# A change to a kernel

A Trainium2 kernel in Tile. Each change is traced through the code before it is run; then its result is given, and at the end why.

## The inputs

From the reference program:

~~~python
D_MODEL = 1024
BATCH = 1
SEQ = 1024
DEPTH = 1
N_M = 4
HD_M = 128
MW = N_M * HD_M
MLSTM_CHUNK = 128
CONV_W = 5
N_A = 4
HD_A = 64
AW = N_A * 2 * HD_A
D_MIX = MW + AW
Q_BLOCK = 128
REL_BUCKETS = 32
REL_MAX_DIST = 128
D_FF = 4 * D_MODEL
EPS = 1e-6
C_QK_M = 0
C_V_M = 2 * MW
C_O_M = 3 * MW
C_G = 4 * MW
C_Q_A = C_G + 4 * N_M
C_K_A = C_Q_A + AW
C_V_A = C_K_A + AW
D_IN = C_V_A + AW
kernel_name = 'hybrid_mlstm_diffattn_block'
_drawn_inputs = setup_inputs
def setup_inputs(seed: int = 0) -> dict:
    key = jax.random.key(seed)
    ks = jax.random.split(key, 20)
    f32 = jnp.float32
    nrm = lambda k, s, sc: jax.random.normal(k, s, f32) * sc
    forget_base = jnp.array([0.0, 1.0, 0.0, 1.0], f32)[:, None] * jnp.linspace(3.0, 6.0, N_M, dtype=f32)[None, :]
    return {
        'x': nrm(ks[0], (BATCH, SEQ, D_MODEL), 1.0),
        'norm1_g': 1.0 + nrm(ks[1], (DEPTH, D_MODEL), 0.02),
        'w_in': nrm(ks[2], (DEPTH, D_MODEL, D_IN), D_MODEL ** -0.5),
        'conv_w': nrm(ks[3], (DEPTH, CONV_W, 2 * MW), CONV_W ** -0.5),
        'conv_b': nrm(ks[4], (DEPTH, 2 * MW), 0.01),
        'gate_b': forget_base[None] + nrm(ks[5], (DEPTH, 4, N_M), 0.1),
        'mlstm_norm_g': 1.0 + nrm(ks[6], (DEPTH, MW), 0.02),
        'q_norm_g': 1.0 + nrm(ks[7], (DEPTH, HD_A), 0.02),
        'k_norm_g': 1.0 + nrm(ks[8], (DEPTH, HD_A), 0.02),
        'lambdas': nrm(ks[9], (DEPTH, 4, HD_A), 0.1),
        'diff_norm_g': 1.0 + nrm(ks[10], (DEPTH, AW), 0.02),
        'rel_bias': nrm(ks[11], (REL_BUCKETS, N_A), 0.5),
        'w_out': nrm(ks[12], (DEPTH, D_MIX, D_MODEL), D_MIX ** -0.5),
        'norm2_g': 1.0 + nrm(ks[13], (DEPTH, D_MODEL), 0.02),
        'w_ff1': nrm(ks[14], (DEPTH, D_MODEL, D_FF), D_MODEL ** -0.5),
        'w_ff2': nrm(ks[15], (DEPTH, D_FF, D_MODEL), D_FF ** -0.5),
    }
def setup_inputs(seed=0):
    import zlib
    import numpy as np
    out = dict(_drawn_inputs(seed))
    spreads = {}
    factors = {'conv_b': 8.0,
     'mlstm_norm_g': 7.942,
     'q_norm_g': 5.437,
     'k_norm_g': 5.831,
     'lambdas': 5.165,
     'diff_norm_g': 5.466,
     'norm2_g': 3.322}
    for name, (base, spread) in spreads.items():
        noise = np.random.default_rng([zlib.crc32(name.encode()), seed]).standard_normal(out[name].shape)
        drawn = base * np.exp(spread * noise) if base else spread * noise
        out[name] = __import__('jax').numpy.asarray(drawn.astype(out[name].dtype))
    for name, factor in factors.items():
        out[name] = (out[name] * factor).astype(out[name].dtype)
    return out
~~~

## The kernel

This version passes the check below. Parts that the changes do not touch are left out, as marked.

~~~python
import heapq
import math
from contextlib import ExitStack, nullcontext
import concourse.bass as bass
import concourse.tile as tile
from concourse import mybir
from concourse._compat import with_exitstack
from concourse.masks import make_identity
F32 = mybir.dt.float32
F32R = mybir.dt.float32r
AF = mybir.ActivationFunctionType
ALU = mybir.AluOpType
PSUM = bass.MemoryType.PSUM
P = 128
S = 1024
D = 1024
KT = D // P
NC = S // P
NH = 4
HB = 512
EPS = 1e-6
# ... lines 22 to 27 left out
V_G1 = 0
V_CW = 8
# ... lines 30 to 32 left out
V_G2 = 64
V_QG = 72
V_KG = 73
V_GI = 74
V_GF = 75
V_LM = 76
# ... lines 39 to 45 stand in the diff
    sc_dram = tc.dram_tile([64, P], F32, name="sc_dram")
    dec_dram = tc.dram_tile([64, 1], F32, name="dec_dram")
    bt_dram = tc.dram_tile([NH, 2048], F32, name="bt_dram")
    r_dram = tc.dram_tile([NC, P], F32, name="r_dram")
    vm_dram = tc.dram_tile([NC, P, 512], F32, name="vm_dram")
    va_dram = tc.dram_tile([NC, P, 512], F32, name="va_dram")
# ... lines 52 to 60 left out
    ones = const.tile([P, P], F32, name="ones")
    nc.gpsimd.memset(ones, 1.0)
    vecs = const.tile([P, V_LM], F32, name="vecs")
    def vcol(i, n=1):
        return vecs[:, i : i + n]
# ... lines 66 to 69 left out
    mhalf = const.tile([P, 16], F32, name="mhalf")
    def rsqrt(out, x, n):
        return nc.gpsimd.tensor_tensor(out, x, mhalf[:, 0:n], op=ALU.pow)
    mg, dg, g2, nqk, lms, nlam = (cst[:, a:b] for a, b in ((4, 8), (8, 12), (12, 20), (20, 21), (22, 24), (24, 25)))
    def parameters():
        nc.vector.tensor_scalar(mg, vcol(V_MG, 4), 0.5 * math.sqrt(P), None, op0=ALU.mult)
        nc.vector.tensor_scalar(dg, vcol(V_DG, 4), math.sqrt(P) * (1.0 - LAM_INIT), None, op0=ALU.mult)
        nc.vector.tensor_scalar(g2, vcol(V_G2, 8), math.sqrt(D), None, op0=ALU.mult)
        nc.vector.tensor_scalar(nqk, vcol(V_QG), vcol(V_KG), -8.0, op0=ALU.mult, op1=ALU.mult)
        for i in range(2):
            l = lam[:, 128 * i : 128 * i + 64]
            nc.vector.tensor_tensor_reduce(
                l, l, lam[:, 128 * i + 64 : 128 * i + 128], 1.0, 0.0, ALU.mult, ALU.add, lms[:, i : i + 1]
            )
        nc.scalar.activation(lms, lms, AF.Exp)
        nc.vector.tensor_tensor(nlam, lms[:, 1:2], lms[:, 0:1], op=ALU.subtract)
        nc.vector.tensor_scalar(nlam, nlam, -LAM_INIT, None, op0=ALU.add)
# ... lines 87 to 91 left out
    apool = actx.enter_context(tc.tile_pool(reuse_waits="tile", name="apool", bufs=1))
    hhi = [apool.tile([P, S], F32R, name=f"hhi{k}") for k in range(KT)]
    hlo = [apool.tile([P, S], F32R, name=f"hlo{k}") for k in range(KT)]
    rb = apool.tile([P, S], F32, name="rb")
    rcol = apool.tile([P, NC], F32, name="rcol")
    latest = [None]
# ... lines 98 to 104 left out
    def mm3(out, ahi, alo, bhi, blo, start, stop):
        nc.tensor.matmul(out, ahi, bhi, start=start, stop=False)
        nc.tensor.matmul(out, ahi, blo, start=False, stop=False)
        latest[0] = nc.tensor.matmul(out, alo, bhi, start=False, stop=stop).ins
    w2ctx, wctx = ExitStack(), ExitStack()
    wraw = w2ctx.enter_context(tc.tile_pool(reuse_waits="tile", name="wraw", bufs=1))
    for i in range(2):
        wraw.tile([P, 1056], F32, tag="raw", name=f"raw_first{i}", bufs=2)
    wraw.tile([P, 56], F32, name="between")
    wpools, wsize = [], (2176, 2176, 2176, 2048, 2176)
    for name, slots, ctx2 in (("wpool2", (0, 1), w2ctx), ("wpool3", (2, 3, 4), wctx)):
        wpools.append(ctx2.enter_context(tc.tile_pool(reuse_waits="tile", name=name, bufs=1)))
        for i in slots:
            wpools[-1].tile([P, wsize[i]], F32R, tag=f"w{i}", name=f"w_first{i}")
    wturn = [0]
    def w_both(i, name, n=1024):
        w = wpools[0 if i < 2 else 1].tile([P, wsize[i]], F32R, tag=f"w{i}", name=f"w_{name}")
        return w[:, 0:n], w[:, n : 2 * n]
    def w_tiles(name, n=1024):
        i = wturn[0] % (5 if len(wpools) == 2 else 2)
        wturn[0] += 1
        raw = wraw.tile([P, 1056], F32, tag="raw", name=f"raw_{name}", bufs=2)
        return *w_both(i, name, n), raw
    def wstage(name, lo_eng, n=1024):
        hi, lo, raw = w_tiles(name, n)
        def load(src, at, n):
            sl = slice(at, at + n)
            nc.sync.dma_start(raw[:, sl], src[:, sl])
            with issued():
                nc.scalar.activation(hi[:, sl], raw[:, sl], AF.Copy)
            lo_eng.tensor_tensor(lo[:, sl], raw[:, sl], hi[:, sl].bitcast(F32), op=ALU.subtract)
        return hi, lo, load
    def wsplit(src, name, lo_eng=None, n=1024):
        hi, lo, load = wstage(name, lo_eng or nc.gpsimd, n)
        load(src, 0, n)
        return hi[:, 0:n], lo[:, 0:n]
    gctx = ExitStack()
    gp = gctx.enter_context(tc.tile_pool(reuse_waits="tile", name="gates", bufs=1, side="right"))
# ... lines 143 to 216 stand in the diff
    psctxA = ExitStack()
    psA = psctxA.enter_context(tc.tile_pool(reuse_waits="tile", name="psA", bufs=2, space=PSUM))
    pending = []
    rate = [1, 1]
    def step():
        rate[1] += rate[0]
        n = int(rate[1])
        rate[1] -= n
        with tc.issue_after(latest[0]):
            while n > 0 and pending:
                try:
                    next(pending[0])
                    n -= 1
                except StopIteration:
                    pending.pop(0)
# ... lines 232 to 244 left out
    clock, table, made = [0.0], [], []
# ... lines 246 to 255 left out
        whi, wlo = wsplit(src, name)
        p = psA.tile([P, S], F32, tag="pj", name=f"pj_{name}")
        for half in range(2):
# ... lines 259 to 265 left out
    def head_norm(pool, src, z, t, name):
        zt = z
        nc.scalar.activation(zt.rearrange("p (a b) -> p a b", a=src.shape[1]), src, AF.Copy, scale=rcol[:, t : t + 1])
        sq = pool.tile([P, 8, 64], F32, tag="zsq", name=f"zsq{name}{t}", bufs=2)
        nc.scalar.activation(sq.rearrange("p a b -> p (a b)"), zt, AF.Square)
        ss = pool.tile([P, 8], F32, tag="zss", name=f"zss{name}{t}", bufs=2)
        nc.vector.tensor_reduce(ss, sq, axis=mybir.AxisListType.X, op=ALU.add)
        last = nc.vector.tensor_scalar(ss, ss, 64 * EPS, None, op0=ALU.add)
        rsqrt(ss, ss, 8)
        with tc.issue_after(last.ins):
            norm_end()
        z8 = zt.rearrange("p (a b) -> p a b", b=64)
        ends.append(lambda: nc.vector.tensor_tensor(z8, z8, ss[:, :, None].to_broadcast([P, 8, 64]), op=ALU.mult))
    ends = []
    def norm_end():
        if ends:
            ends.pop()()
    def head_turn(pool, tag, bufs, z, g, is_q):
        dst = q_dram if is_q else k_dram
        yield
        if is_q or g == 1:
            yield
        if g == 1 and not is_q:
            yield
        for h in range(NH):
            p = psM.tile([P, HB], F32, tag="sA", name=f"pz{is_q}{g}{h}")
            for t in range(4):
                nc.tensor.transpose(p[:, t * P : (t + 1) * P], z[:, t, h * P : (h + 1) * P], ident)
            tags = tag.split()
            zz = pool.tile([P, 2, HB], F32, tag=tags[h % len(tags)], name=f"zz{is_q}{g}{h}", bufs=bufs).bitcast(F32R)
            if is_q:
                pr = p.rearrange("p (b t) -> p b t", t=P)[:, :, ::-1]
                zv = zz.rearrange("p i (b t) -> p i b t", t=P)
                act(zv[:, 0], pr, AF.Copy, scale=nqk)
                nc.vector.scalar_tensor_tensor(
                    zv[:, 1], pr, nqk, zv[:, 0].bitcast(F32), op0=ALU.mult, op1=ALU.subtract
                )
            else:
                act(zz[:, 0], p, AF.Copy)
                nc.vector.tensor_tensor(zz[:, 1], p, zz[:, 0].bitcast(F32), op=ALU.subtract)
            nc.scalar.dma_start(dst[h][g], zz.bitcast(F32))
            yield
# ... lines 308 to 361 stand in the diff
            nc.tensor.transpose(pt[0:64, i * P : (i + 1) * P], gt[:, i].rearrange("p r c -> p (r c)"), ident)
        it = gp.tile([64, P], F32, name="it")
        ft = gp.tile([64, P], F32, name="ft")
        nc.vector.tensor_scalar(it, pt[0:64, 0:P], vecs[0:64, V_GI : V_GI + 1], None, op0=ALU.add)
        nc.vector.tensor_scalar(ft, pt[0:64, P : 2 * P], vecs[0:64, V_GF : V_GF + 1], None, op0=ALU.add)
        w = gp.tile([64, P], F32, name="w")
        nc.scalar.activation(w, ft, AF.Abs)
        nc.scalar.activation(w, w, AF.Exp, scale=-1.0)
# ... lines 370 to 395 left out
        for (rows, _), at in zip(dirs, (P - 1, 0)):
# ... lines 397 to 426 left out
        ends = gp.tile([64, 3], F32, name="ends")
# ... lines 428 to 436 left out
        for (rows, _), at in zip(dirs, (P - 1, 0)):
# ... lines 438 to 445 left out
        nc.scalar.activation(fl, fl, AF.Exp, bias=lnk[0:64, :], scale=-1.0)
        yield
        yield
        pt = psM.tile([P, HB], F32, tag="sA", name="pt")
        for i, (src, dst) in enumerate(((u, ucol), (ws, wcol), (fl, fcol))):
# ... lines 451 to 487 stand in the diff
    pad = mpool.tile([P, S + 4], F32, name="pad")
    nc.gpsimd.memset(pad[:, 0:2], 0.0)
    nc.gpsimd.memset(pad[:, S + 2 : S + 4], 0.0)
    E = mybir.EngineType
    order = ExitStack()
    order.enter_context(tc.manual_schedule(engines={E.PE, E.DVE, E.Activation, E.Pool}))
# ... lines 494 to 505 left out
    W, PJ = {}, {4: pj0}
# ... lines 507 to 512 left out
    W[0], W[1] = ahead[1], ahead[2]
    def w_room(x):
        W[x] = w_tiles(f"c{x}" if x < 8 else f"va{x - 8}")
        nc.sync.dma_start(W[x][2][:, 0:1024], w_c[x] if x < 8 else w_va[x - 8])
    def w_hi(x):
        hi, _, raw = W[x]
        act(hi[:, 0:1024], raw[:, 0:1024], AF.Copy)
    def w_lo(x):
        hi, lo, raw = W[x]
# ... lines 522 to 533 left out
        raw = wraw.tile([P, 1056], F32, tag="raw", name=f"raw_o{h}", bufs=2)
        hi, lo = w_both(h, f"o{h}")
# ... lines 536 to 538 left out
        hi, _, raw = gate_w[h][0]
        act(hi[:, 0:1024], raw[:, 0:1024], AF.Copy)
    def g_lo(h):
        hi, lo, raw = gate_w[h][0]
# ... lines 543 to 564 left out
    def mlstm(h, q, k, at):
# ... lines 566 to 569 left out
        def values():
            V["va"] = va = mpool.tile([P, NC, 129], F32, tag="va", name=f"va{h}", bufs=2)
            nc.gpsimd.memset(va[:, :, 128:129], 1.0)
            nc.sync.dma_start(va[:, :, 0:128], vm_dram[:, :, h * P : (h + 1) * P].rearrange("c p v -> p c v"))
        def load(g):
            V["e", g] = mpool.tile([P, 2, HB], F32, tag="e", name=f"e{h}{g}", bufs=2)
            V["qs", g] = mpool.tile([P, 2, HB], F32, tag="qs", name=f"qs{h}{g}", bufs=2)
            for src, dst in ((m_dram, V["e", g]), (sc_dram, V["qs", g])):
                nc.sync.dma_start(
                    dst,
                    bass.AP(
                        tensor=src.tensor, offset=src.offset + (h * 8 + 4 * g) * P,
                        ap=[[0, P], [32 * P, 2], [1, HB]],
                    ),
                )
# ... lines 585 to 707 left out
            piece(f"S{g}", scores, g)
            piece(f"U{g}", scaled, g)
        for c in range(NC):
            piece(f"T{c}", sums, c)
        for g in range(2):
            piece(f"N{g}", divide, g)
# ... lines 714 to 719 stand in the diff
    for h in range(NH):
        q = conv(h, h, end_at[h], "Q")
        k = conv(h, 4 + h, end_at[4 + h], "K")
        mlstm(h, q, k, max(end_at[h], end_at[4 + h]))
    def va_done(t, p):
        vt = z1[:, t % 4]
        nc.scalar.activation(vt, p, AF.Copy, scale=rcol[:, t : t + 1])
        nc.scalar.dma_start(va_dram[t], vt)
    def rows(tp):
        p = psA.tile([P, S], F32, tag="pj", name=f"pva{tp}")
        last = tp == NC // 2 - 1
        turn = [(j, k, range(3)) for k in range(KT) for j in range(2)]
        if tp == 0:
            turn = []
# ... lines 734 to 737 left out
        elif not last:
            turn = [(j, k, range(3)) for j in range(2) for k in range(KT)]
        n = 0
        for j, k, some in turn:
            t = 2 * tp + j
            tt = slice(t * P, (t + 1) * P)
            o = (k % 2) * HB
            whi, wlo = [x[:, o : o + HB] for x in W[8 + k // 2][:2]]
# ... lines 746 to 757 left out
        PJ[x] = p = psA.tile([P, S], F32, tag="pj", name=f"pj_c{x}")
        for half in range(2):
# ... lines 760 to 781 left out
    tpool = bctx.enter_context(tc.tile_pool(reuse_waits="tile", name="tpool", bufs=1, side="right"))
# ... lines 783 to 785 left out
    spool = spctx.enter_context(tc.tile_pool(reuse_waits="tile", name="spool", bufs=1))
    psctx = ExitStack()
    psB = psctx.enter_context(tc.tile_pool(reuse_waits="tile", name="psB", bufs=1, space=PSUM))
    for tag, bufs in (("pl", 2), ("pav", 1), ("pw", 1)):
# ... lines 790 to 793 left out
    for half in range(2):
# ... lines 795 to 801 left out
        h, half, hd = it.h, it.half, it.head
# ... lines 803 to 809 left out
        nc.sync.dma_start(hd.toe, bass.AP(tensor=bt_dram.tensor, offset=bt_dram.offset + first, ap=[[1, P], [1, NTOE]]))
    def att_load_v(it):
        h, half, hd = it.h, it.half, it.head
# ... lines 813 to 850 left out
        it.ats[j2] = at = tpool.tile([P, HB], F32, tag="at", name=f"at{it.qb}{it.h}{j2}", bufs=4)
# ... lines 852 to 860 left out
        it.on = tpool.tile([P, P], F32, tag="on", name=f"on{it.qb}{it.h}", bufs=6)
# ... lines 862 to 869 left out
        h, half = items[0].h, items[0].half
# ... lines 871 to 900 left out
    order = ExitStack()
    order.enter_context(tc.manual_schedule(engines={E.PE, E.DVE, E.Activation, E.Pool, E.SP}))
# ... lines 903 to 911 left out
    def split_ahead(tiles, src, lo_eng, t, pre, floor=-99.0):
        T = {}
        def room():
            T[0] = tiles()
            nc.sync.dma_start(T[0][2][:, 0:1024], src)
        def hi():
            act(T[0][0][:, 0:1024], T[0][2][:, 0:1024], AF.Copy)
        def lo():
            h, l, raw = T[0]
            lo_eng.tensor_tensor(l[:, 0:1024], raw[:, 0:1024], h[:, 0:1024].bitcast(F32), op=ALU.subtract)
# ... lines 922 to 926 left out
    def gate_pieces():
        w_at = [A["PF"] + 4 * h * A["PS"] for h in range(NH)]
        for h in range(NH):
            T = gate_w[h] if h < 2 else split_ahead(lambda h=h: w_tiles(f"o{h}"), w_c[8 + h], nc.gpsimd, w_at[h], "P")
# ... lines 931 to 933 left out
        sl = slice(g * HB, (g + 1) * HB)
# ... lines 935 to 942 left out
        def room():
            V["mf"] = spool.tile([P, HB], F32, tag="mf", name=f"mfo{h}{g}")
            nc.sync.dma_start(V["mf"], mf_dram[h][g])
# ... lines 946 to 963 left out
    def swap():
# ... lines 965 to 968 left out
        ypool = ctx.enter_context(tc.tile_pool(reuse_waits="tile", name="ypool", bufs=1))
# ... lines 970 to 972 left out
        opool = cctx.enter_context(tc.tile_pool(reuse_waits="tile", name="opool", bufs=1))
# ... lines 974 to 976 left out
    def w_out(n, half=0):
        raw = opool.tile([P, 1024], F32, tag="raw", name=f"raw_wo{half}{n}", bufs=2)
        hi = opool.tile([P, 1024], F32R, tag="woh", name=f"hi_wo{half}{n}", bufs=3)
        return hi, opool.tile([P, 1024], F32R, tag="wol", name=f"lo_wo{half}{n}", bufs=3), raw
    def first_half():
        sl = slice(0, HB)
        for n in range(KT):
            t = A["OF"] + 2 * n * A["OS"]
            T = split_ahead(lambda n=n: w_out(n), w_o[n], nc.gpsimd, t, "O")
# ... lines 986 to 1000 left out
            V["sq"] = acc[0] if n == 0 else opool.tile([P, HB], F32, tag="ysq", name=f"ysq0{n}", bufs=1)
# ... lines 1002 to 1005 left out
                nc.vector.tensor_tensor(acc[0], acc[0], V["sq"], op=ALU.add)
# ... lines 1007 to 1041 left out
        hi, lo, _ = V["w"][0]
# ... lines 1043 to 1053 left out
        V["sq"] = acc[1] if n == 0 else opool.tile([P, HB], F32, tag="ysq", name=f"ysq1{n}", bufs=1)
# ... lines 1055 to 1058 left out
            nc.vector.tensor_tensor(acc[1], acc[1], V["sq"], op=ALU.add)
# ... lines 1060 to 1066 left out
    ends = {0: 3.75, 1: 4.0}
    for n in range(2, KT):
        parts_at[n] = ((2 * n, 0, 4), (2 * n + 1, 4, 8))
        ends[n] = 2 * n + 2.0
# ... lines 1071 to 1075 left out
        for p, first, end in parts_at[n]:
# ... lines 1077 to 1087 left out
    tpool.tile([P, 88], F32, name="above")
    bctx.close()
    mctx2, fctx = ExitStack(), ExitStack()
    mpool2 = mctx2.enter_context(tc.tile_pool(reuse_waits="tile", name="mpool2", bufs=1, side="right"))
    y1pool = mctx2.enter_context(tc.tile_pool(reuse_waits="tile", name="y1pool", bufs=1, side="right"))
    xctx = ExitStack()
    xpool = xctx.enter_context(tc.tile_pool(reuse_waits="tile", name="xpool", bufs=1, side="right"))
    yq.append([y1pool.tile([P, 2, HB], F32, tag=f"y1_{j}", name=f"y1_{j}") for j in range(KT // 2)])
    y.append([yq[1][n // 2][:, n % 2] for n in range(KT)])
    def parts(pool, name, shape, tag=None, bufs=1):
        return [pool.tile(shape, F32R, tag=f"{tag or name}{x}", name=f"{name}{x}", bufs=bufs) for x in "hl"]
    def cut_hi(dst, src, idx=slice(None)):
        nc.scalar.activation(dst[0][idx], src, AF.Copy)
    def cut_lo(dst, src, idx=slice(None)):
        nc.vector.tensor_tensor(dst[1][idx], src, dst[0][idx].bitcast(F32), op=ALU.subtract)
# ... lines 1103 to 1124 left out
    def block(k, l):
        return [yq[l][2 * k], yq[l][2 * k + 1]]
# ... lines 1127 to 1129 left out
    psF = ctx.enter_context(tc.tile_pool(reuse_waits="tile", name="psF", bufs=1, space=PSUM))
# ... lines 1131 to 1145 left out
    x2pool = fctx.enter_context(tc.tile_pool(reuse_waits="tile", name="x2pool", bufs=1))
    xf |= {i: parts(x2pool, f"x{i}", [P, 4, HB]) for i in (3, 6, 5, 7, 4)}
    order = ctx.enter_context(ExitStack())
# ... lines 1149 to 1155 left out
    table = []
    def when(t, f, *args):
        table.append((t + moved.get(len(table), 0.0), len(table), f, args))
    bank = {}
    def product(p, wf, wi, i, start, stop):
        for k in range(4):
            kt = slice(k * P, (k + 1) * P)
            wh, wl = (x[wi][:, kt] for x in wf)
            xh, xl = (x[:, k] for x in xf[i])
            go = start and k == 0
            nc.tensor.matmul(p, wh, xh, start=go, stop=False, skip_group_check=True)
            nc.tensor.matmul(p, wh, xl, start=False, stop=False, skip_group_check=True)
            nc.tensor.matmul(p, wl, xh, start=False, stop=stop and k == 3, skip_group_check=True)
# ... lines 1169 to 1172 left out
        bank[c, x] = psF.tile([P, HB], F32, tag=f"q{q}", name=f"m{c}_{x}")
        return bank[c, x]
    at = lambda i: (slice(None), i)
    ops = {
        1: lambda c: product(psum(c, 0), w_a(c), at(0), 1, True, True),
        2: lambda c: product(bank[c, 0], w_a(c), at(1), 2, False, True),
        6: lambda c: product(psum(c, 1), wb, at(0), 6, True, True),
        5: lambda c: product(psum(c, 2), we, at(1), 5, True, True),
        7: lambda c: product(psum(c, 3), we, at(0), 7, True, True),
# ... lines 1182 to 1194 left out
        last = (1, 6, 2, 5, 7, 3, 4)
# ... lines 1196 to 1200 left out
    t1, tv, tw, sq1, sq2, gs1, gs2 = {}, {}, {}, {}, {}, {}, {}
    sub, add = ALU.subtract, ALU.add
    def mlp_tile(tag, c, bufs=1):
        return mpool2.tile([P, HB], F32, tag=tag, name=f"{tag}_{c}", bufs=bufs)
    def store(i, c, src, eng=nc.sync):
        eng.dma_start(g_dram[i - 1][c // 2][c % 2], src)
    def relu2(t, src=None, to=None):
# ... lines 1208 to 1212 left out
        t1[c] = mlp_tile("x1", c, 2)
# ... lines 1214 to 1223 left out
        t1[c] = mlp_tile("x1", f"b{c}", 2)
# ... lines 1225 to 1283 left out
    parts_of = {
        "a": lambda c: (w_a(c), raw_e[c]),
        "d": lambda c: (wd[c % 2], raw_o[c][:, 1]),
        "u": lambda c: (wb, raw_e[c][:, 0], at(0)),
        "3": lambda c: (wb, raw_e[c][:, 1], at(1)),
        "e": lambda c: (we, raw_o[c]),
# ... lines 1290 to 1369 left out
    NJ = N_PAIR // 2
    steps = [(i, j) for i in (1, 6, 2, 5, 7, 3, 4) for j in range(NJ)]
    step_at = {ij: T2 + 2 * s for s, ij in enumerate(steps)}
    za, zs, zd, zt = [None] * NJ, [None] * NJ, [None] * NJ, {}
    zpools = {}
    def open_za():
        xctx.close()
        zpools["a"] = mctx2.enter_context(tc.tile_pool(reuse_waits="tile", name="zapool", bufs=1, side="right"))
    def open_z():
        fctx.close()
        zpools["z"] = ctx.enter_context(tc.tile_pool(reuse_waits="tile", name="zpool", bufs=1))
    when(ends_at[2, N_PAIR - 1], open_za)
    when(T2, open_z)
    def z_tile(name, tag, bufs=1, pool="z"):
# ... lines 1384 to 1391 left out
        zs[j] = z_load(z_tile(f"zs{j}", f"zs{j}"), j, 1, 0)
# ... lines 1393 to 1395 left out
        zt[i, j] = z_load(z_tile(f"zt{i}_{j}", "zt", 3), j, 0, 1)
# ... lines 1397 to 1451 left out
    def room(d, n, name, tag):
        if n % 2 == 0:
            t = y1pool.tile([P, 2, HB], F32, tag=f"y1_{tag + n // 2}", name=f"{name}{n}")
            d[n], d[n + 1] = t[:, 0], t[:, 1]
# ... lines 1456 to 1526 left out
def kernel(x, norm1_g, w_in, conv_w, conv_b, gate_b, mlstm_norm_g, q_norm_g, k_norm_g, lambdas,
# ... lines 1528 to 1530 left out
    from concourse.bass_utils import run_bass_kernel_spmd
    w = np.asarray(w_in)[0]
    def ctile(m):
        n = m.shape[1] // P
        return np.ascontiguousarray(m.reshape(-1, P, n, P).transpose(2, 1, 0, 3)).reshape(n, P, -1)
# ... lines 1536 to 1543 stand in the diff
    vec[:, V_G1 : V_G1 + 8] = per(norm1_g)
    vec[:, V_CW : V_CW + 40] = np.asarray(conv_w)[0].reshape(5, 8, P).transpose(2, 1, 0).reshape(P, 40)
    vec[:, V_CB : V_CB + 8] = per(conv_b)
    vec[:, V_MG : V_MG + 4] = per(mlstm_norm_g)
    vec[:, V_DG : V_DG + 4] = per(diff_norm_g)
    vec[:, V_G2 : V_G2 + 8] = per(norm2_g)
    vec[:, V_QG] = np.tile(np.asarray(q_norm_g)[0], 2)
    vec[:, V_KG] = np.tile(np.asarray(k_norm_g)[0], 2)
    gb = np.asarray(gate_b)[0].reshape(2, 2, 4)
    vec[0:64, V_GI] = np.repeat(gb[:, 0, :].reshape(8), 8)
    vec[0:64, V_GF] = np.repeat(gb[:, 1, :].reshape(8), 8)
    vec[:, V_LM : V_LM + 256] = np.asarray(lambdas)[0].reshape(1, 256)
    ins = {
# ... lines 1557 to 1566 stand in the diff
        "vec": vec,
        "rel": np.ascontiguousarray(rel_bias),
    }
    nc = bacc.Bacc("TRN2", target_bir_lowering=False, num_devices=1, dynamic_dma_scratch_size=8192)
    arrays, args = {}, []
    for name, a in ins.items():
        arrays[f"in_{name}_dram"] = a
        args.append(nc.dram_tensor(f"in_{name}_dram", a.shape, mybir.dt.from_np(a.dtype), kind="ExternalInput").ap())
# ... lines 1575 to 1580 left out
~~~

## The check

Each version is built for the chip and then run in the instruction-level simulator with its race detector on. The run must end, and the outputs must be finite and agree with the reference within bounds. A version can fail by a data race, a semaphore race, a deadlock, NaN or inf, wrong values, a read of memory that it has not written, or a refusal by the build. The simulator fills memory that was never written with NaN and refuses most reads of bytes that still belong to an earlier tile. Tile gives a tile its slot at its first write; tiles of one tag take their slots in the order in which the code first writes them, while other ready work may be reordered; a deadlock over slots is found when the kernel is built.

## Change 1, to the kernel above

~~~diff
--- before.py
+++ after.py
@@ -39,7 +39,7 @@
 V_N = V_LM + 256
 N_HALF = 528
 @with_exitstack
-def hybrid_block_kernel(ctx: ExitStack, tc: tile.TileContext, xT, xR, w_v, w_kg, w_c, w_va, w_qa, w_o, w_1, w_2, vec, rel, outT):
+def hybrid_block_kernel(ctx: ExitStack, tc: tile.TileContext, xT, xR, w_v, w_k, w_c, w_va, w_qg, w_o, w_1, w_2, vec, rel, outT):
     nc = tc.nc
     const = ctx.enter_context(tc.tile_pool(reuse_waits="tile", name="const", bufs=1))
     m_dram = tc.dram_tile([64, P], F32, name="m_dram")
@@ -143,74 +143,247 @@
     kgctx = ExitStack()
     kgp = kgctx.enter_context(tc.tile_pool(reuse_waits="tile", name="kgp", bufs=1, side="right"))
     sctx = ExitStack()
-    stp = sctx.enter_context(tc.tile_pool(reuse_waits="tile", name="start", bufs=2, side="right"))
-    with tc.tile_pool(reuse_waits="tile", name="ps0", bufs=8, space=PSUM) as ps0:
-        lam = stp.tile([P, 256], F32, name="lam", bufs=1)
-        total = stp.tile([P, NC], F32, name="total", bufs=1)
-        pv = [ps0.tile([P, HB], F32, tag="pv", name=f"pv{t}") for t in range(NC)]
+    stp = sctx.enter_context(tc.tile_pool(reuse_waits="tile", name="start", bufs=1, side="right"))
+    order = ExitStack()
+    order.enter_context(tc.manual_schedule())
+    zs = [kgp.tile([P, 4, HB], F32, tag="z0", name="z0"), None]
+    with tc.tile_pool(reuse_waits="tile", name="ps0", bufs=1, space=PSUM) as ps0:
+        lam = stp.tile([P, 256], F32, name="lam")
+        total = stp.tile([P, NC], F32, name="total")
+        rpad = stp.tile([P, 32], F32, name="rpad")
+        rrow = stp.tile([P, 32], F32, name="rrow")
+        H1, H2 = slice(0, HB), slice(HB, S)
+        sub, add, mult = ALU.subtract, ALU.add, ALU.mult
+        jobs = []
+        def at(t, f, *args):
+            jobs.append((t, len(jobs), f, args))
+        G = 0.682
+        T0 = 5.0
+        def pe(p, i):
+            return T0 + G * (16 * p + i)
+        X = [ps0.tile([P, HB], F32, tag=f"x{t}", name=f"pv{t}") for t in range(4)]
+        Z = [None] * 4
         for _ in range(9):
-            nc.tensor.matmul(pv[0][:, 0:P], ones, ones, start=True, stop=True)
-        xts = {}
-        for k in range(KT):
-            parts = 2 if k < 2 else 1
-            n = S // parts
-            xts[k] = xt = stp.tile([P, S], F32, tag="xt", name=f"xt{k}", bufs=4)
-            if k == 0:
-                whi, wlo, raw_v = w_tiles("v0")
-                nc.scalar.dma_start(raw_v[:, 0:HB], w_v[0][:, 0:HB])
-                nc.scalar.activation(mhalf, ones[:, 0:16], AF.Copy, scale=-0.5)
-                nc.vector.tensor_copy(whi[:, 0:HB], raw_v[:, 0:HB])
-            elif k % 2 == 0:
-                whi, wlo, wload = wstage(f"v{k}", nc.vector)
-                wload(w_v[k // 2], 0, 1024)
-            for i in range(parts):
-                sl = slice(i * n, (i + 1) * n)
-                if k == 0 and i == 0:
-                    nc.sync.dma_start(vecs[:, 0:V_CW], vec[:, 0:V_CW])
-                load = nc.sync.dma_start(xt[:, sl], xT[k][:, sl])
-                nc.scalar.activation(hhi[k][:, sl], xt[:, sl], AF.Copy, scale=vcol(V_G1 + k))
-                last = nc.vector.scalar_tensor_tensor(
-                    hlo[k][:, sl], xt[:, sl], vcol(V_G1 + k), hhi[k][:, sl].bitcast(F32), op0=ALU.mult, op1=ALU.subtract
-                )
-                if k == 0:
-                    h = slice(i * HB, (i + 1) * HB)
-                    if i == 1:
-                        nc.sync.dma_start(raw_v[:, h], w_v[0][:, h])
-                        nc.scalar.activation(whi[:, h], raw_v[:, h], AF.Copy)
-                    nc.vector.tensor_tensor(wlo[:, h], raw_v[:, h], whi[:, h].bitcast(F32), op=ALU.subtract)
-            o = (k % 2) * HB
-            ops = [(hhi[k], whi), (hlo[k], whi), (hhi[k], wlo)]
-            order = [(t, i) for t in range(NC) for i in range(3)]
-            if k == 0:
-                order = [(t, i) for h in range(2) for i in range(3) for t in range(4 * h, 4 * h + 4)]
-            for t, i in order:
-                a, b = ops[i]
-                nc.tensor.matmul(
-                    pv[t], a[:, t * P : (t + 1) * P], b[:, o : o + HB], start=k == 0 and i == 0, stop=k == KT - 1 and i == 2
-                )
-            if k == 2:
-                with tc.issue_after(load.ins):
-                    nc.sync.dma_start(vecs[:, V_CW:], vec[:, V_CW:V_LM])
-                    nc.sync.dma_start(lam, vec[:, V_LM:])
-            if k == 5:
-                with tc.issue_after(last.ins):
-                    parameters()
+            nc.tensor.matmul(X[0][:, 0:P], ones, ones, start=True, stop=True)
+        nc.scalar.activation(mhalf, ones[:, 0:16], AF.Copy, scale=-0.5)
+        def half(tag, name):
+            return stp.tile([P, HB], F32, tag=tag, name=name)
+        def two(tag, name):
+            return [stp.tile([P, 2, HB], F32, tag=f"{tag}{i}", name=f"{name}{i}") for i in range(2)]
+        x12, x21 = ([half(f"{g}{j}", f"xt{g}{j}") for j in range(4)] for g in ("xc", "xb"))
+        x11, x22 = ([x[j // 2][:, j % 2] for j in range(4)] for x in (two("xa", "xta"), two("xd", "xtd")))
+        hs = gp.tile([P, 4, HB], F32, tag="z1", name="hs")
+        hs = [hs[:, j] for j in range(4)]
+        kr = [wraw.tile([P, 1056], F32, tag="raw", name=f"raw_k{i}", bufs=2) for i in range(2)]
+        kr = [kr[j // 2][:, (j % 2) * HB : (j % 2 + 1) * HB] for j in range(4)]
+        k1 = wpools[1].tile([P, wsize[4]], F32, tag="w4", name="raw_k1")
+        k1 = [k1[:, j * HB : (j + 1) * HB] for j in range(4)]
+        v0 = [half(f"v{j}", f"xtv{j}") for j in range(4)]
+        v1 = [None] * 4
+        sb = [stp.tile([P, 2, HB], F32R, tag=f"s{j}", name=f"sums{j}") for j in range(4)]
+        g1 = [vcol(V_G1 + k) for k in range(KT)]
+        def parts_of(k, cols):
+            return hhi[k][:, cols], hlo[k][:, cols]
+        A11 = [parts_of(j, H1) for j in range(4)]
+        A12 = [parts_of(4 + j, H1) for j in range(4)]
+        A21 = [parts_of(j, H2) for j in range(4)]
+        A22 = [parts_of(4 + j, H2) for j in range(4)]
+        SB = [(x[:, 0], x[:, 1]) for x in sb]
+        def pair(slot, name):
+            hi, lo = w_both(slot, name)
+            return [(hi[:, i * HB : (i + 1) * HB], lo[:, i * HB : (i + 1) * HB]) for i in range(2)]
+        W = {}
+        def room(name, i, slot):
+            W.setdefault(name, [None] * 4)[2 * i : 2 * i + 2] = pair(slot, f"{name}_{i}")
+        def src(w, j):
+            return w[j // 2][:, (j % 2) * HB : (j % 2 + 1) * HB]
+        def hi(dst, x, g=None):
+            if g is None:
+                nc.scalar.activation(dst[0], x, AF.Copy)
+            else:
+                nc.scalar.activation(dst[0], x, AF.Copy, scale=g)
+        def lo(dst, x, eng=nc.vector):
+            eng.tensor_tensor(dst[1], x, dst[0].bitcast(F32), op=sub)
+        def lo_g(dst, x, g):
+            nc.vector.scalar_tensor_tensor(dst[1], x, g, dst[0].bitcast(F32), op0=mult, op1=sub)
+        def wlo(name, j, x, eng=nc.vector):
+            lo(W[name][j], x, eng)
+        def whi(name, j, x):
+            hi(W[name][j], x)
+        def vt(out, a, b, op, eng=nc.vector):
+            eng.tensor_tensor(out, a, b, op=op)
+        def mul_add(out, x, g, y, op=add):
+            nc.vector.scalar_tensor_tensor(out, x, g, y, op0=mult, op1=op)
+        def load(dst, s, eng=nc.sync):
+            eng.dma_start(dst, s)
+        def load_v1(i):
+            x = stp.tile([P, 2, HB], F32, tag=f"xd{i}", name=f"xtw{i}")
+            v1[2 * i : 2 * i + 2] = x[:, 0], x[:, 1]
+            load(x.rearrange("p a b -> p (a b)"), w_v[2 + i])
+        load(vecs[:, 0:V_CW], vec[:, 0:V_CW])
+        for j in range(4):
+            load(x11[j], xT[j][:, H1])
+            load(kr[j], src(w_k, j), nc.scalar if j == 0 else nc.sync)
+        for j in range(4):
+            load(x12[j], xT[4 + j][:, H1])
+            load(k1[j], src(w_k[2:], j))
+        for j in range(4):
+            load(x21[j], xT[j][:, H2])
+            load(x22[j], xT[4 + j][:, H2])
+            load(v0[j], src(w_v, j))
+        load(vecs[:, V_CW:], vec[:, V_CW:V_LM])
+        load(lam, vec[:, V_LM:])
+        for i in range(2):
+            at(0, room, "k0", i, i)
+            at(0, room, "k1", i, 2 + i)
+        for j in range(4):
+            t = 3.5 + 1.7 * j
+            at(t, hi, A11[j], x11[j], g1[j])
+            at(t + 0.1, whi, "k0", j, kr[j])
+            at(t + 0.6, lo_g, A11[j], x11[j], g1[j])
+            at(t + 0.7, wlo, "k0", j, kr[j])
+            t = 10.5 + 1.7 * j
+            at(t, hi, A12[j], x12[j], g1[4 + j])
+            at(t + 0.1, whi, "k1", j, k1[j])
+            at(t + 0.6, lo_g, A12[j], x12[j], g1[4 + j])
+            at(t + 0.7, wlo, "k1", j, k1[j])
+        at(16.05, room, "t1", 0, 0)
+        at(16.05, room, "t1", 1, 1)
+        for j in range(4):
+            t = 18.5 + 2.6 * j
+            at(t, hi, (hs[j],), x22[j], g1[4 + j])
+            at(t + 0.5, vt, kr[j], v0[j], kr[j], sub, nc.gpsimd)
+            at(t + 0.6, hi, A22[j], x22[j], g1[4 + j])
+            at(t + 0.8, mul_add, hs[j], x21[j], g1[j], hs[j])
+            at(t + 1.6, hi, SB[j], hs[j])
+            at(t + 1.7, lo_g, A22[j], x22[j], g1[4 + j])
+            at(t + 1.9, whi, "t1", j, kr[j])
+            at(t + 2.3, lo, SB[j], hs[j])
+            at(t + 2.6, wlo, "t1", j, kr[j], nc.gpsimd)
+        d = x21
+        for j in range(4):
+            at(29.0 + 1.4 * j, mul_add, hs[j], x11[j], g1[j], hs[j], sub)
+            at(29.8 + 1.4 * j, hi, A21[j], hs[j])
+            at(30.5 + 1.4 * j, lo, A21[j], hs[j])
+        at(26.95, room, "t2", 0, 2)
+        at(26.95, room, "t2", 1, 3)
+        at(25.0, load_v1, 0)
+        at(30.1, load_v1, 1)
+        for j in range(4):
+            at(31.0 + 1.3 * j, lambda j=j: vt(kr[j], kr[j], v1[j], sub, nc.gpsimd))
+            at(32.6 + 1.5 * j, whi, "t2", j, kr[j])
+            at(33.5 + 1.5 * j, wlo, "t2", j, kr[j])
+        for i in range(2):
+            at(37.7, room, "t3", i, (4, 0)[i])
+        for j in range(4):
+            at(36.0 + 1.3 * j, vt, d[j], x11[j], x21[j], sub, nc.gpsimd)
+            at(41.0 + 1.3 * j, lambda j=j: vt(v0[j], v1[j], v0[j], sub, nc.gpsimd))
+            at(38.5 + 1.4 * j, hi, SB[j], d[j], g1[j])
+            at(39.2 + 1.4 * j, lo_g, SB[j], d[j], g1[j])
+            at(42.2 + 1.4 * j, whi, "t3", j, v0[j])
+            at(46.5 + 1.3 * j, wlo, "t3", j, v0[j], nc.gpsimd)
+            at(44.5 + 0.8 * j, mul_add, x12[j], x12[j], g1[4 + j], hs[j])
+        k1b, x21b = [None] * 4, [None] * 4
+        def load_k1(j):
+            k1b[j] = half(f"v{j}", f"xtk{j}")
+            load(k1b[j], src(w_k[2:], j))
+        def load_x21(j):
+            x21b[j] = half(f"xb{j}", f"xtx{j}")
+            load(x21b[j], xT[j][:, H2])
+        for i in range(2):
+            at((37.8, 48.7)[i], room, "v1", i, 1 + i)
+            at((54.2, 54.2)[i], room, "t4", i, (4, 3)[i])
+        for j in range(4):
+            at(50.5 + 0.1 * j, load_k1, j)
+            at((40.5, 49.0)[j // 2] + 0.8 * (j % 2), lambda j=j: whi("v1", j, v1[j]))
+            at(51.7 + 1.3 * j, lambda j=j: wlo("v1", j, v1[j], nc.gpsimd))
+            at(50.5 + 1.0 * j, hi, A21[j], x12[j])
+            at(51.2 + 1.0 * j, lo, A21[j], x12[j])
+            at(57.0 + 1.3 * j, lambda j=j: vt(kr[j], kr[j], k1b[j], add, nc.gpsimd))
+            at(59.5 + 1.3 * j, whi, "t4", j, kr[j])
+            at(62.2 + 1.3 * j, wlo, "t4", j, kr[j], nc.gpsimd)
+            at(51.0 + 0.1 * j, load_x21, j)
+            at(pe(6, 0) + 0.7 * j, lambda j=j: hi(A21[j], x21b[j], g1[j]))
+            at(pe(6, 0) + 0.7 * j + 0.6, lambda j=j: lo_g(A21[j], x21b[j], g1[j]))
+        def bank(t):
+            Z[t] = ps0.tile([P, HB], F32, tag=f"z{t}", name=f"pvz{t}")
+        def product(out, a, b, j, t, start, stop):
+            tt = slice(t * P, (t + 1) * P)
+            (ah, al), (bh, bl) = a[j], b[j]
+            o = out[t]
+            for n, (x, y) in enumerate(((ah, bh), (ah, bl), (al, bh))):
+                latest[0] = nc.tensor.matmul(
+                    o, x[:, tt], y, start=start and j == 0 and n == 0, stop=stop and j == 3 and n == 2,
+                    skip_group_check=True,
+                ).ins
+        turn = [(i // 4, i % 4) for i in range(8)] + [(2 + m % 2, m // 2) for m in range(8)]
+        plan = (
+            (X, A11, "k0", True, False), (Z, A12, "k1", True, True), (Z, SB, "t1", True, False),
+            (X, A21, "t2", False, False), (X, SB, "t3", False, False), (Z, A21, "v1", False, True),
+            (X, A22, "t4", False, True),
+        )
+        for p, (out, a, b, start, stop) in enumerate(plan):
+            for i, (j, t) in enumerate(turn):
+                if out is Z and start and j == 0:
+                    at(pe(p, i) - 0.001, bank, t)
+                at(pe(p, i), lambda *z: product(z[0], z[1], W[z[2]], *z[3:]), out, a, b, j, t, start, stop)
+        u2 = []
+        def keep(t):
+            if t == 0:
+                u2.append(kgp.tile([P, 4, HB], F32, tag="z1", name="u2"))
+            nc.scalar.activation(u2[0][:, t], X[t], AF.Copy)
+        vr = {}
+        def keep3(t):
+            vr[4 + t] = half(f"xc{t}", f"vr{4 + t}")
+            nc.scalar.activation(vr[4 + t], X[t], AF.Copy)
+        def values(t):
+            if t % 2 == 0:
+                x = stp.tile([P, 2, HB], F32, tag=f"xd{t // 2}", name=f"vr{t}")
+                vr[t], vr[t + 1] = x[:, 0], x[:, 1]
+            nc.vector.tensor_tensor(vr[t], Z[t], u2[0][:, t], op=add)
+        def values_out(t):
+            nc.scalar.activation(vr[t], vr[t], AF.Copy, scale=rcol[:, t : t + 1])
+            nc.scalar.dma_start(vm_dram[t], vr[t])
+        def keys_out(t):
+            if t == 0:
+                zs[1] = kgp.tile([P, 4, HB], F32, tag="z1", name="z1")
+            nc.scalar.activation(zs[1][:, t], X[t], AF.Copy)
+        for t in range(4):
+            e = lambda p, t=t: pe(p, 9.9 + 2 * t) + 0.3
+            at(e(0), lambda t=t: nc.scalar.activation(zs[0][:, t], X[t], AF.Copy))
+            at(e(1), lambda t=t: nc.vector.tensor_tensor(zs[0][:, t], Z[t], zs[0][:, t], op=add))
+            at(e(3), keep, t)
+            at(e(4), keep3, t)
+            at(e(4) + 0.7, lambda t=t: nc.vector.tensor_tensor(vr[4 + t], Z[t], vr[4 + t], op=add))
+            at(e(5), values, t)
+            at(65.5 + 0.8 * t, values_out, 4 + t)
+            at(e(5) + 3.0, values_out, t)
+            at(e(6), keys_out, t)
+        xr = {}
+        def row_load(t):
+            xr[t] = stp.tile([P, 2, HB], F32, tag=f"xa{t % 2}", name=f"xr{t}")
+            load(xr[t].rearrange("p a b -> p (a b)"), xR[t])
+        def row_square(t):
+            nc.scalar.activation(xr[t], xr[t], AF.Square, accum_out=total[:, t : t + 1])
+        def row_factor():
+            nc.vector.tensor_scalar(rcol, total, 1.0 / D, EPS, op0=mult, op1=add)
+            rsqrt(rcol, rcol, NC)
+        def row_turn():
+            nc.vector.tensor_copy(rpad[:, 0:NC], rcol)
+            nc.vector.transpose(rrow, rpad)
+            for g in range(4):
+                nc.gpsimd.dma_start(r_dram[:, 32 * g : 32 * g + 32], rrow[32 * g : 32 * g + NC, :])
+            nc.gpsimd.dma_start(rb, bass.AP(tensor=r_dram.tensor, offset=r_dram.offset, ap=[[0, P], [1, S]]))
+        at(15.0, nc.gpsimd.memset, rpad, 0.0)
+        at(14.0, parameters)
         for t in range(NC):
-            xr = stp.tile([P, S], F32, tag="xt", name=f"xr{t}", bufs=4)
-            nc.gpsimd.dma_start(xr, xR[t])
-            nc.scalar.activation(xr, xr, AF.Square, accum_out=total[:, t : t + 1])
-        nc.vector.tensor_scalar(rcol, total, 1.0 / D, EPS, op0=ALU.mult, op1=ALU.add)
-        rsqrt(rcol, rcol, NC)
-        nc.scalar.dma_start(r_dram.rearrange("c p -> p c"), rcol)
-        nc.sync.dma_start(rb, bass.AP(tensor=r_dram.tensor, offset=r_dram.offset, ap=[[0, P], [1, S]]))
-        vr = [stp.tile([P, S], F32, tag="xt", name=f"vr{i}", bufs=4) for i in range(4)]
-        vr = [vr[t // 2][:, (t % 2) * HB : (t % 2 + 1) * HB] for t in range(NC)]
-        for t in range(NC):
-            if t % 2 == 0:
-                nc.scalar.activation(vr[t], pv[t], AF.Copy, scale=rcol[:, t : t + 1])
-            else:
-                nc.vector.tensor_scalar(vr[t], pv[t], rcol[:, t : t + 1], None, op0=ALU.mult)
-            nc.scalar.dma_start(vm_dram[t], vr[t])
+            at(41.3 + 2.6 * t, row_load, t)
+            at(44.0 + 2.6 * t, row_square, t)
+        at(63.0, row_factor)
+        at(65.5, row_turn)
+        for _, _, f, args in sorted(jobs, key=lambda x: x[:2]):
+            f(*args)
+        order.close()
     sctx.close()
     mctx = ExitStack()
     psM = mctx.enter_context(tc.tile_pool(reuse_waits="tile", name="psM", bufs=2, space=PSUM))
@@ -308,54 +481,38 @@
             if bufs == 2:
                 yield
     def distance_bias():
-        rt = kgp.tile([NH, 32], F32, name="rt")
+        rt = kgp2.tile([NH, 32], F32, name="rt")
         nc.sync.dma_start(rt, rel.rearrange("b h -> h b"))
-        bt = kgp.tile([NH, 2048], F32, name="bt")
+        bt = kgp2.tile([NH, 2048], F32, name="bt")
         nc.vector.memset(bt[:, 2047:2048], 0.0)
         for b, first, end in _buckets():
             nc.vector.tensor_scalar(
                 bt[:, first:end], rt[:, b : b + 1].to_broadcast([NH, end - first]), -1.0, None, op0=ALU.mult
             )
         nc.scalar.dma_start(bt_dram, bt)
-    def key_weights(i):
-        w = w_tiles(f"kg{i}", 1088)
-        raw = w[2][:, 0 : 2 * N_HALF].rearrange("p (i n) -> p i n", i=2)
-        hi, lo = (x.rearrange("p (i n) -> p i n", i=2)[:, :, 544 - N_HALF :] for x in w[:2])
-        nc.sync.dma_start(raw, w_kg[i].rearrange("p (i n) -> p i n", i=2))
+    def key_norm(t):
+        zt = zs[t // 4][:, t % 4]
+        sq = kgp.tile([P, 8, 64], F32, tag="zsq", name=f"zsqk{t}", bufs=2)
+        nc.scalar.activation(sq.rearrange("p a b -> p (a b)"), zt, AF.Square, scale=rcol[:, t : t + 1])
+        ss = kgp.tile([P, 8], F32, tag="zss", name=f"zssk{t}", bufs=2)
+        nc.vector.tensor_reduce(ss, sq, axis=mybir.AxisListType.X, op=ALU.add)
+        last = nc.vector.tensor_scalar(ss, ss, 64 * EPS, None, op0=ALU.add)
+        rsqrt(ss, ss, 8)
+        with tc.issue_after(last.ins):
+            norm_end()
+        z8 = zt.rearrange("p (a b) -> p a b", b=64)
+        def end():
+            nc.vector.tensor_scalar(ss, ss, rcol[:, t : t + 1], None, op0=ALU.mult)
+            nc.vector.tensor_tensor(z8, z8, ss[:, :, None].to_broadcast([P, 8, 64]), op=ALU.mult)
+        ends.append(end)
+    def query_weights(i, slot):
+        hi, lo = (x.rearrange("p (i n) -> p i n", i=2)[:, :, 544 - N_HALF :] for x in w_both(slot, f"qa{i}", 1088))
+        raw = wraw.tile([P, 1056], F32, tag="raw", name=f"raw_qa{i}", bufs=2)
+        raw = raw.rearrange("p (i n) -> p i n", i=2)
+        nc.sync.dma_start(raw, w_qg[i].rearrange("p (i n) -> p i n", i=2))
         nc.scalar.activation(hi, raw, AF.Copy)
         nc.vector.tensor_tensor(lo, raw, hi.bitcast(F32), op=ALU.subtract)
         return hi, lo
-    wkg = [key_weights(i) for i in range(4)]
-    halves = (slice(0, 256), slice(256, N_HALF))
-    gt = gp.tile([P, 2, 8, NC], F32, name="gt")
-    z1 = gp.tile([P, 4, HB], F32, name="z1")
-    zs = [kgp.tile([P, 4, HB], F32, tag="z", name=f"z{i}", bufs=2) for i in range(2)]
-    pkg = {}
-    for t in range(NC):
-        if t < NC - 1:
-            ts = (t,) if t < NC - 2 else (t, t + 1)
-            for a in ts:
-                pkg[a] = psA.tile([P, 2, HB], F32, tag="pj", name=f"pkg{a}")
-            blocks = [(k, t) for k in range(KT)] if len(ts) == 1 else sorted(
-                ((k, a) for k in range(KT) for a in ts), key=lambda x: (x[0] + 1.5 * (x[1] - t), x[1])
-            )
-            for n, (k, a, j) in enumerate((k, a, j) for k, a in blocks for j in range(2)):
-                tt = slice(a * P, (a + 1) * P)
-                hi, lo = wkg[k // 2]
-                mm3(
-                    pkg[a][:, j, 0 : halves[j].stop - halves[j].start], hhi[k][:, tt], hlo[k][:, tt],
-                    hi[:, k % 2, halves[j]], lo[:, k % 2, halves[j]], k == 0, k == KT - 1,
-                )
-                if n % 8 == 7:
-                    step()
-        p = pkg[t]
-        g = p[:, 1, 256:272].rearrange("p (i r) -> p i r", i=2)
-        nc.vector.tensor_scalar(gt[:, :, :, t], g, rcol[:, t : t + 1], None, op0=ALU.mult)
-        head_norm(kgp, p[:, :, 0:256], zs[t // 4][:, t % 4], t, "k")
-        if t == 2:
-            distance_bias()
-        if t == 4:
-            pending.append(head_turn(kgp, "zz", 4, zs[0], 0, False))
     def gates():
         pt = psM.tile([P, HB], F32, tag="sA", name="pgt")
         for i in range(2):
@@ -451,37 +608,54 @@
             nc.tensor.transpose(pt[:, i * 64 : i * 64 + 64], src, ident[0:64, 0:64])
             nc.vector.tensor_copy(dst, pt[:, i * 64 : i * 64 + 64])
         nc.sync.dma_start(decb, bass.AP(tensor=dec_dram.tensor, offset=dec_dram.offset, ap=[[0, P], [1, 64]]))
-    def row_block(src, name, lo_eng, done):
-        w = [wsplit(src[i], f"{name}{i}", lo_eng) for i in range(4)]
-        for tp in range(NC // 2):
-            p = psA.tile([P, S], F32, tag="pj", name=f"p{name}{tp}")
-            last = tp == NC // 2 - 1
-            order = [(j, k) for k in range(KT) for j in range(2)] if last else [(j, k) for j in range(2) for k in range(KT)]
-            for n, (j, k) in enumerate(order):
-                t = 2 * tp + j
-                tt = slice(t * P, (t + 1) * P)
-                o = (k % 2) * HB
+    zz2ctx = ExitStack()
+    kgp2 = zz2ctx.enter_context(tc.tile_pool(reuse_waits="tile", name="kgp2", bufs=1, side="right"))
+    wqg = [query_weights(i, slot) for i, slot in enumerate((0, 1, 2, 4))]
+    wturn[0] = 3
+    halves = (slice(0, 256), slice(256, N_HALF))
+    gt = gp.tile([P, 2, 8, NC], F32, name="gt")
+    zs.append(kgp2.tile([P, 4, HB], F32, name="z2"))
+    z1 = gp.tile([P, 4, HB], F32, tag="z1", name="z1")
+    for t in range(4):
+        key_norm(t)
+    pqa = {}
+    for t in range(NC):
+        if t < NC - 1:
+            ts = (t,) if t < NC - 2 else (t, t + 1)
+            for a in ts:
+                pqa[a] = psA.tile([P, 2, HB], F32, tag="pj", name=f"pqa{a}")
+            blocks = [(k, t) for k in range(KT)] if len(ts) == 1 else sorted(
+                ((k, a) for k in range(KT) for a in ts), key=lambda x: (x[0] + 1.5 * (x[1] - t), x[1])
+            )
+            for n, (k, a, j) in enumerate((k, a, j) for k, a in blocks for j in range(2)):
+                tt = slice(a * P, (a + 1) * P)
+                hi, lo = wqg[k // 2]
                 mm3(
-                    p[:, j * HB : (j + 1) * HB], hhi[k][:, tt], hlo[k][:, tt],
-                    w[k // 2][0][:, o : o + HB], w[k // 2][1][:, o : o + HB], k == 0, k == KT - 1,
+                    pqa[a][:, j, 0 : halves[j].stop - halves[j].start], hhi[k][:, tt], hlo[k][:, tt],
+                    hi[:, k % 2, halves[j]], lo[:, k % 2, halves[j]], k == 0, k == KT - 1,
                 )
-                if n % 4 == 3:
+                if n % 8 == 7:
                     step()
-            for j in range(2):
-                done(2 * tp + j, p[:, j * HB : (j + 1) * HB])
+        if t < 4:
+            key_norm(4 + t)
+        p = pqa[t]
+        g = p[:, 1, 256:272].rearrange("p (i r) -> p i r", i=2)
+        nc.vector.tensor_scalar(gt[:, :, :, t], g, rcol[:, t : t + 1], None, op0=ALU.mult)
+        head_norm(kgp, p[:, :, 0:256], (zs[2] if t < 4 else z1)[:, t % 4], t, "q")
+        if t == 0:
+            pending.append(head_turn(kgp2, "zz", 4, zs[0], 0, False))
+        if t == 2:
+            distance_bias()
+        if t == 4:
+            pending.append(head_turn(kgp2, "zz", 4, zs[1], 1, False))
+            pending.append(head_turn(kgp2, "zz", 4, zs[2], 0, True))
     norm_end()
-    pending.append(head_turn(kgp, "zz", 4, zs[1], 1, False))
-    pending.append(gates())
-    zs.append(kgp.tile([P, 4, HB], F32, tag="z", name="z2", bufs=2))
-    def qa_done(t, p):
-        head_norm(kgp, p[:, None, :], (zs[2] if t < 4 else z1)[:, t % 4], t, "q")
-        if t == 4:
-            pending.append(head_turn(kgp, "zz", 4, zs[2], 0, True))
-    row_block(w_qa, "qa", nc.vector, qa_done)
-    norm_end()
+    gate_steps = gates()
+    next(gate_steps)
     pj0 = proj(w_c[4], "c4")
     ahead = {n: wsplit(w_c[c], f"c{c}") for n, c in ((1, 0), (2, 1))}
     drain()
+    zz2ctx.close()
     kgctx.close()
     mpctx = ExitStack()
     mpool = mpctx.enter_context(tc.tile_pool(reuse_waits="tile", name="mpool", bufs=1, side="right"))
@@ -714,6 +888,8 @@
             piece(f"R{g}", squares, g)
             piece(f"F{g}", unit, g)
             piece(f"M{g}", turned, g)
+    for n in range(9):
+        heapq.heappush(table, (0.3 + 1.2 * n, 10**6 + n, next, (gate_steps, None)))
     z1_turn = head_turn(mpool, "qs e", 2, z1, 1, True)
     for n in range(4):
         when(O[f"Z{n}"], lambda first: [next(z1_turn, None) for _ in range(4 if first else 2)], n == 0)
@@ -1536,8 +1712,8 @@
     def block(m):
         return np.ascontiguousarray(m.reshape(4, 2, P, 512).transpose(0, 2, 1, 3)).reshape(4, P, 1024)
     gates = w[:, 2048:2064].reshape(1024, 2, 2, 4).transpose(0, 2, 1, 3).reshape(1024, 16)
-    kg = np.concatenate([w[:, 2576:3088], gates], axis=1)
-    kg = np.ascontiguousarray(kg.reshape(4, 2, P, N_HALF).transpose(0, 2, 1, 3))
+    qg = np.concatenate([w[:, 2064:2576], gates], axis=1)
+    qg = np.ascontiguousarray(qg.reshape(4, 2, P, N_HALF).transpose(0, 2, 1, 3))
     cols = np.concatenate([w[:, 0:1024], w[:, 1536:2048]], axis=1)
     vec = np.zeros((P, V_N), np.float32)
     per = lambda a: np.asarray(a)[0].reshape(-1, P).T
@@ -1557,10 +1733,10 @@
         "xT": np.ascontiguousarray(np.asarray(x)[0].T).reshape(KT, P, S),
         "xR": np.ascontiguousarray(np.asarray(x)[0]).reshape(NC, P, D),
         "w_v": block(w[:, 1024:1536]),
-        "w_kg": kg.reshape(4, P, 1056),
+        "w_k": block(w[:, 2576:3088]),
         "w_c": ctile(cols),
         "w_va": block(w[:, 3088:3600]),
-        "w_qa": block(w[:, 2064:2576]),
+        "w_qg": qg.reshape(4, P, 1056),
         "w_o": ctile(np.asarray(w_out)[0]),
         "w_1": ctile(np.asarray(w_ff1)[0]),
         "w_2": np.ascontiguousarray(np.asarray(w_ff2)[0]).reshape(N_FF, P, 1024),
~~~

### Trace

1. Hunks in order.
   - Signature: `w_kg`/`w_qa` become `w_k`/`w_qg`.
   - Start block: `stp` has `bufs=1` and tags xa, xb, xc, xd, v, s. `ps0` has tags x0..x3 and z0..z3. Seven products run under `manual_schedule()`, and `rcol` is turned through `rpad`/`rrow`/`r_dram`.
   - `distance_bias` moves to `kgp2`. `key_norm` and `query_weights` are new, and the gate columns ride with the queries.
   - `row_block` is removed. `gates()` is advanced once, then by nine heap entries.
   - The host builds `w_k` and `w_qg`.

2. Algebra. Let the blocks of B be k0, k1 (keys) and v0, v1 (values).
   - `hs` = x22·g, then x21·g + hs = S1. At 29.0, x11·g − hs gives −S2.
   - `kr` = v0 − k0 = T1, then T1 − v1 = −T2, then + k1 = −T4.
   - `d` = x11 − x21 = S3, `v0` = v1 − v0 = T3, and `x12`·g + (−S2) = S4.
   - Product 0 gives X = A11·k0. `zs[0]` is that plus Z = A12·k1, the first-half keys.
   - Product 3 adds (−S2)(−T2), giving U2. Product 4 adds S3·T3, giving U3. U3 plus Z (S1·T1) is the second-half values.
   - Product 5 adds S4·v1 to Z, and adding U2 gives the first-half values. Product 6 adds A22·(−T4) to X, the second-half keys.
   - All signs agree with the seven-product identity.

3. PSUM. Eight tags of [P,512] fp32 are eight banks. Is X read before a product ends or after the next one starts?
   - In `turn`, row block t ends at index 9+2t, and `e` uses 9.9+2t plus 0.3.
   - Product 3, t=0: the end is at 5+0.682·57 = 43.9 and the copy at 44.8. For t=3, `keep` is at 48.88 and product 4 touches X[3] at 5+0.682·67 = 50.7.
   - Z at product 4, t=3: the read is at 60.49 and product 5 writes Z[3] at 61.6.
   - Z at product 1, t=3: the read is at 27.06 and the new bank is at 28.9.
   - Each accumulation has its own bank, so one `start` clears no other group's bits. The Trainium skill's PSUM page permits a synchronised read in mid-group.

4. Activation buffers.
   - `A21` holds −S2 from 29.8. Product 3 reads it until 5+0.682·63 = 47.97, and S4 is written at 50.5.
   - Product 5 reads S4 until 69.8. The true second half returns at `pe(6, 0)` = 70.47, so the later projections read the real activations.
   - `SB` holds S1 until 37.05 and is rewritten at 38.5; product 4 starts at 48.65.

5. Slots of the start pool. Does a new tile's first write come before the old tile's last reader?
   - xd0: `lo_g` at 22.8, `load_v1` at 25.0. xd1: 28.0 against 30.1.
   - v3: the last gpsimd `wlo` of t3 is at 50.4, and `load_k1(3)` is at 50.8.
   - xa: the last `d` reads are at 39.9, and `row_load(0)` is at 41.3. Load 2 at 46.5 follows square 0 at 44.0.
   - xc: x12 is read until 54.2 and `keep3` starts at 55.7.
   - xd for `vr`: `wlo` of v1 ends at 55.6, and `values` starts at 66.6.
   - Each wait points to an earlier job in the sorted order, so no cycle appears here.

6. Weight slots.
   - t1 goes into 0,1 at 16.05, after k0's last read at 15.23.
   - t2 goes into 2,3 at 26.95, after 26.14.
   - t3 goes into 4,0 at 37.7. Raw k1 in slot 4 is long read, and t1's last read is at 37.05.
   - v1 goes into 1 and 2, at 37.8 and 48.7, after 37.05 and 47.97.
   - t4 goes into 4 and 3 at 54.2. The first half of t3 is last read at 5+0.682·71 = 53.4.

7. Row factors.
   - The eighth square is at 62.2, the factor at 63.0 and the turn at 65.5.
   - `rpad` is fully zeroed at 15.0, so `transpose` reads no unwritten byte.
   - The Trainium skill's VectorE page says this transpose works in 32×32 blocks. Hence `rrow[32g+t, j]` is the factor of token 128t+32g+j, which matches the write to `r_dram`.
   - `values_out` for 4..7 starts at 65.5, after the factor.

8. Space in bytes.
   - `stp`: five groups of 8192, sums 16384 and small tiles 1312, in all 58656.
   - `kgp`: 16384+4096+64 = 20544. Activations: 65536. `rb`+`rcol`: 4128. Weights: 43008. `wraw`: 8672. Together these are 200544.
   - With 8192 of scratch the limit is about 221000, which leaves about 20500 for `gp` and `const`.
   - The printed part of `gp` is `z1` at 8192, `gt` at 512 and several 512-byte gate tiles. The rest is left out, so the total cannot be formed.

9. Norms.
   - `key_norm` squares z·rcol and multiplies z by rcol times the root, which equals the old scaled result.
   - The pending end of key 3 runs inside `key_norm(4)`, before the turn of `zs[0]` is queued. The end of key 7 runs inside query 3's norm, and that of query 3 inside query 4's. The turns read finished tiles.
   - `u2` and `zs[1]` share a slot: `values` reads until 70.7, and `keys_out` begins at 77.5.

10. Gates. `gt` is complete before the first `next`. The rest uses `gp` and `psM`, both open, and closing `kgctx` harms no printed gate tile. Nine steps end at 9.9. The `m_dram` readers' times and some yields are left out.

11. Weight turns after the change.
   - `wturn[0] = 3` gives c4 slot 3, c0 slot 4 and c1 slot 0. The remaining rooms keep the old cyclic distance from the tiles they replace.
   - Five c and four va rooms would bring the counter to 15, where the old count reached 24. With one pool left, o2 would then take slot 1 instead of 0, still occupied by `o1`. Preparing o2 before o1's last product could stall Activation into a cycle.
   - The pool switch, any reset of the counter and the lead times stand in left-out lines, so the question stays open.

12. Weighing. The algebra, the banks and the start-block reuse close. The riskiest new access is the reuse of Z and `A21` across products, closed by the sorted order and the times in steps 3 and 4. The turn parity in step 11 remains a real threat of deadlock and the space in step 8 a smaller one; neither is established by a printed line. The forecast leans to a pass.

Verdict before the run: it passes the check (chance of passing: 60 in 100).

### Result

The version passed the check.

## Why change 1 passed

A near version deadlocked:

~~~text
DeadlockException: Deadlock detected!
Tile xtw0_510 (needed by I-511, InstDMACopy from kernel.py::217) is waiting for a slot of tag 'xb0' of pool 'start' (bufs=1); all of that tag's slots are held by xtxb0_271.
Tile raw_qa0_968 (needed by I-969, InstDMACopy from kernel.py::507) is waiting for a slot of tag 'raw' of pool 'wraw' (bufs=2); all of that tag's slots are held by raw_k0_278, raw_k1_279.
If the tiles on a line above must be live at the same time, raise bufs= for their tag or give some of them another tag.
  line 1747, in kernel: with tile.TileContext(nc) as tc:
~~~

From that version to this one (the hunks that bear on the fault; 6 others are left out):

~~~diff
--- before.py
+++ after.py
@@ -216,7 +217,8 @@
         def load(dst, s, eng=nc.sync):
             eng.dma_start(dst, s)
-        def load_v1(j):
-            v1[j] = half(f"xb{j}", f"xtw{j}")
-            load(v1[j], src(w_v[2:], j))
+        def load_v1(i):
+            x = stp.tile([P, 2, HB], F32, tag=f"xd{i}", name=f"xtw{i}")
+            v1[2 * i : 2 * i + 2] = x[:, 0], x[:, 1]
+            load(x.rearrange("p a b -> p (a b)"), w_v[2 + i])
         load(vecs[:, 0:V_CW], vec[:, 0:V_CW])
         for j in range(4):
@@ -252,12 +254,11 @@
             at(t, hi, (hs[j],), x22[j], g1[4 + j])
             at(t + 0.5, vt, kr[j], v0[j], kr[j], sub, nc.gpsimd)
+            at(t + 0.6, hi, A22[j], x22[j], g1[4 + j])
             at(t + 0.8, mul_add, hs[j], x21[j], g1[j], hs[j])
             at(t + 1.6, hi, SB[j], hs[j])
+            at(t + 1.7, lo_g, A22[j], x22[j], g1[4 + j])
             at(t + 1.9, whi, "t1", j, kr[j])
             at(t + 2.3, lo, SB[j], hs[j])
-            at(t + 2.6, wlo, "t1", j, kr[j])
-            at(t + 1.7, vt, x21[j], x11[j], x21[j], sub, nc.gpsimd)
-            at(t + 2.7, hi, A22[j], x22[j], g1[4 + j])
-            at(31 + 0.75 * j, lo_g, A22[j], x22[j], g1[4 + j])
+            at(t + 2.6, wlo, "t1", j, kr[j], nc.gpsimd)
         d = x21
         for j in range(4):
@@ -267,6 +268,7 @@
         at(26.95, room, "t2", 0, 2)
         at(26.95, room, "t2", 1, 3)
+        at(25.0, load_v1, 0)
+        at(30.1, load_v1, 1)
         for j in range(4):
-            at(27.0 + 0.7 * j, load_v1, j)
             at(31.0 + 1.3 * j, lambda j=j: vt(kr[j], kr[j], v1[j], sub, nc.gpsimd))
             at(32.6 + 1.5 * j, whi, "t2", j, kr[j])
@@ -275,9 +277,10 @@
             at(37.7, room, "t3", i, (4, 0)[i])
         for j in range(4):
-            at(36.5 + 1.3 * j, lambda j=j: vt(v0[j], v1[j], v0[j], sub, nc.gpsimd))
+            at(36.0 + 1.3 * j, vt, d[j], x11[j], x21[j], sub, nc.gpsimd)
+            at(41.0 + 1.3 * j, lambda j=j: vt(v0[j], v1[j], v0[j], sub, nc.gpsimd))
             at(38.5 + 1.4 * j, hi, SB[j], d[j], g1[j])
             at(39.2 + 1.4 * j, lo_g, SB[j], d[j], g1[j])
-            at(39.0 + 1.4 * j, whi, "t3", j, v0[j])
-            at(42.0 + 1.3 * j, wlo, "t3", j, v0[j], nc.gpsimd)
+            at(42.2 + 1.4 * j, whi, "t3", j, v0[j])
+            at(46.5 + 1.3 * j, wlo, "t3", j, v0[j], nc.gpsimd)
             at(44.5 + 0.8 * j, mul_add, x12[j], x12[j], g1[4 + j], hs[j])
         k1b, x21b = [None] * 4, [None] * 4
~~~

The riskiest place is where the second value weights, `v1`, go while the differences `d = x21` are still needed. `load_v1` takes tags `xd0` and `xd1` at 25.0 and 30.1. Their old contents, `x22`, are last read by `at(t + 1.7, lo_g, A22[j], x22[j], g1[4 + j])`, at 22.8 for the first pair and 28.0 for the second.

In the near version `load_v1` used `half(f"xb{j}", f"xtw{j}")` at 27.0 + 0.7j. There `xb0` still held `x21[0]`, overwritten with the difference, whose readers `hi` and `lo_g` into `SB` stand at 38.5 and 39.2. Before them, at 31.0, stands the `kr[j]` minus `v1[j]` subtraction, which feeds "t2". Product 3 uses "t2" and comes before the product that reads those sums. The new tile waited for readers ordered behind its own consumers. The message names this: `xtw0_510` waits for `xb0`, held by `xtxb0_271`. Its second line likely follows from it: `kr` is never finished, so `raw_qa0_968` gets no slot.

The deciding rule comes from the code and message: with one slot and a fixed schedule, the old tile's last reader must not depend on the new tile.

On a chip. No chip run of this version is shown, and a pass in the simulator leaves that open.

The trace in hindsight. Step 5 decided it: its `xd0` and `xd1` comparisons, 22.8 against 25.0 and 28.0 against 30.1, recount correctly. It left out `xb`, the tag named in the near version's message: there `d` is last read at 43.4 and `load_x21` starts at 51.0. The result settles step 8's space doubt and, as far as the build's deadlock check goes, step 11's doubt about slot parity. Steps 8, 10 and 11 rested partly on left-out lines.

To carry over. When a load is given a one-slot tag under a manual schedule, list the old tile's last readers, including those under an alias such as `d = x21`, and check that none comes after an instruction that needs the new load.
